# A change to a kernel

A Trainium2 kernel in Tile. Each change is traced through the code before it is run; then its result is given, and at the end why.

## The inputs

From the reference program:

~~~python
D_MODEL = 1024
BATCH = 1
SEQ = 512
DEPTH = 2
GRID_W = 64
CTX_LEN = 256
NORM_EPS = 1e-6
ROPE_THETA = 10000.0
RET_HEADS = 4
RET_DK = 128
RET_DV = 256
RET_CHUNK = 128
SWA_HEADS = 16
SWA_KV_HEADS = 2
SWA_HD = 64
WINDOW = 128
GA_HEADS = 8
GA_KV_HEADS = 2
GA_HD = 128
Q_BLOCK = 128
N_EXPERTS = 16
N_GROUPS = 4
EXPERTS_PER_GROUP = N_EXPERTS // N_GROUPS
TOP_K = 2
D_EXPERT = 512
MOE_BLOCK = 128
RET_QK = RET_HEADS * RET_DK
RET_V = RET_HEADS * RET_DV
SWA_Q = SWA_HEADS * SWA_HD
SWA_KV = SWA_KV_HEADS * SWA_HD
GA_Q = GA_HEADS * GA_HD
GA_KV = GA_KV_HEADS * GA_HD
SPLITS = (RET_QK, RET_QK, RET_V, RET_V, SWA_Q, SWA_KV, SWA_KV, GA_Q, GA_KV, GA_KV, D_MODEL, D_MODEL, D_MODEL)
D_IN = 2 * RET_QK + 2 * RET_V + SWA_Q + 2 * SWA_KV + GA_Q + 2 * GA_KV + 3 * D_MODEL
kernel_name = 'hybrid_retention_swa_gqa_moe_dit'
_drawn_inputs = setup_inputs
def setup_inputs(seed: int = 0) -> dict:
    key = jax.random.key(seed)
    ks = jax.random.split(key, 24)
    f32 = jnp.float32
    nrm = jax.random.normal
    def w(k, shape, fan_in, scale=1.0):
        return nrm(k, shape, f32) * (scale * fan_in ** -0.5)
    def gain(k, shape):
        return 1.0 + 0.02 * nrm(k, shape, f32)
    decay0 = jnp.log(2.0 ** (5.0 + jnp.arange(RET_HEADS, dtype=f32)) - 1.0)
    return {
        'x': nrm(ks[0], (BATCH, SEQ, D_MODEL), f32),
        'c': nrm(ks[1], (BATCH, D_MODEL), f32),
        'ctx': nrm(ks[2], (BATCH, CTX_LEN, D_MODEL), f32),
        'c_ctx': nrm(ks[3], (D_MODEL,), f32),
        'w_mod': w(ks[4], (DEPTH, D_MODEL, 6 * D_MODEL), D_MODEL, 0.5),
        'b_mod': 0.01 * nrm(ks[5], (DEPTH, 6 * D_MODEL), f32),
        'g_norm1': gain(ks[6], (DEPTH, D_MODEL)),
        'g_norm2': gain(ks[7], (DEPTH, D_MODEL)),
        'w_in': w(ks[8], (DEPTH, D_MODEL, D_IN), D_MODEL),
        'ret_decay_logit': decay0 + 0.1 * nrm(ks[9], (DEPTH, 2, RET_HEADS), f32),
        'swa_sink': 0.5 * nrm(ks[10], (DEPTH, SWA_HEADS), f32),
        'g_qnorm': gain(ks[11], (DEPTH, GA_HD)),
        'g_knorm': gain(ks[12], (DEPTH, GA_HD)),
        'w_br_ret': w(ks[13], (DEPTH, RET_V, D_MODEL), RET_V),
        'w_br_swa': w(ks[14], (DEPTH, SWA_Q, D_MODEL), SWA_Q),
        'w_br_ga': w(ks[15], (DEPTH, GA_Q, D_MODEL), GA_Q),
        'w_out': w(ks[16], (DEPTH, D_MODEL, D_MODEL), D_MODEL),
        'w_router': w(ks[17], (D_MODEL, N_EXPERTS), D_MODEL),
        'b_router': 0.01 * nrm(ks[18], (N_EXPERTS,), f32),
        'w_gate': w(ks[19], (DEPTH, N_EXPERTS, D_MODEL, D_EXPERT), D_MODEL),
        'w_up': w(ks[20], (DEPTH, N_EXPERTS, D_MODEL, D_EXPERT), D_MODEL),
        'w_down': w(ks[21], (DEPTH, N_EXPERTS, D_EXPERT, D_MODEL), D_EXPERT),
        'g_final': gain(ks[22], (D_MODEL,)),
    }
def setup_inputs(seed=0):
    import zlib
    import numpy as np
    out = dict(_drawn_inputs(seed))
    spreads = {}
    factors = {'g_norm1': 2.807, 'swa_sink': 64.0, 'g_qnorm': 5.292, 'g_knorm': 8.0, 'g_final': 7.955}
    for name, (base, spread) in spreads.items():
        noise = np.random.default_rng([zlib.crc32(name.encode()), seed]).standard_normal(out[name].shape)
        drawn = base * np.exp(spread * noise) if base else spread * noise
        out[name] = __import__('jax').numpy.asarray(drawn.astype(out[name].dtype))
    for name, factor in factors.items():
        out[name] = (out[name] * factor).astype(out[name].dtype)
    return out
~~~

## The kernel

This version passes the check below. Parts that the changes do not touch are left out, as marked.

~~~python
import math
from contextlib import ExitStack
import concourse.bass as bass
import concourse.tile as tile
from concourse import mybir
from concourse._compat import with_exitstack
F32 = mybir.dt.float32
F32R = mybir.dt.float32r
BF16 = mybir.dt.bfloat16
I32 = mybir.dt.int32
AF = mybir.ActivationFunctionType
OP = mybir.AluOpType
AX = mybir.AxisListType
D = 1024
NIMG, NCTX = 4, 2
NE = 16
# ... lines 17 to 21 left out
MW = 12
# ... lines 23 to 26 left out
class Weights:
# ... lines 28 to 31 left out
        self.live = {}
# ... lines 33 to 89 left out
    def pump(self, n=1, ahead=64):
        for _ in range(n):
            if self.made - self.taken >= ahead or not self.make():
                break
    def get(self):
# ... lines 95 to 98 left out
        c = self.chunks.pop(i)
# ... lines 100 to 112 left out
def tile_dit(ctx, tc, a, out):
# ... lines 114 to 127 left out
    def small(shape, dtype, name, bufs=1):
# ... lines 129 to 142 left out
    modd = {l: dram.tile([2, 6, D], F32, name=f"modd{l}") for l in range(2)}
# ... lines 144 to 149 left out
    xa = {l: dram.tile([6, 128, D], F32, name=f"xa{l}") for l in range(2)}
    xb = {0: dram.tile([6, 128, D], F32, name="xb0")}
    h2d = {l: dram.tile([(6 - 2 * l) * 128, D], F32, name=f"h2d{l}") for l in range(2)}
    yd = {l: dram.tile([2 * (6 - 2 * l) * 128, D], F32, name=f"yd{l}") for l in range(2)}
    tabd = {l: dram.tile([768 * NE, 4], I32, name=f"tabd{l}") for l in range(2)}
# ... lines 155 to 161 left out
    def moe_plan(l):
        seq = [("G", 0)]
        for e in range(NE):
            seq.append(("U", e))
            if e + 1 < NE:
                seq.append(("G", e + 1))
            seq.append(("D", e))
# ... lines 169 to 172 left out
    def mod_share(l):
        nm = 6 if l == 0 else 4
        total, slots = 4 * len(mod_blocks(l)), 3 * nm * 2
# ... lines 176 to 186 left out
    for kind, l, b in plan:
        how, ph = "split", 2 * l
        if kind == "br":
# ... lines 190 to 192 left out
            for m in range(6 if l == 0 else 4):
                specs.append((o_src(l, b, m), how, ph))
                for n in range(2):
                    if m == 0:
                        specs += [(a["w_br"][l, b, n][c], how, ph) for c in range(4)]
                    for _ in range(share.pop(0)):
                        specs.append((mod_chunks[l].pop(0), how, ph))
# ... lines 200 to 206 left out
        else:
            what, e = b
            srcs, how, ph = [a[{"G": "w_gate", "U": "w_up", "D": "w_down"}[what]][l, e]], "hold", 2 * l + 1
# ... lines 210 to 271 left out
    wr = small([128, 8, NE], F32, "wr")
    br = small([128, NE], F32, "br")
# ... lines 274 to 291 left out
    def late_consts():
        for t, n in ((c128, "c128"), (s128, "s128"), (c64, "c64"), (s64, "s64"), (wr, "w_router")):
            nc.sync.dma_start(t, a[n])
        nc.sync.dma_start(br, bc(a["b_router"], NE))
# ... lines 296 to 322 left out
    def mod_gen(l, n, pool, tag, w):
        v, half = divmod(n, 2)
        def row(name):
            return pool.tile([2, w], F32, tag=tag, name=f"{name}{l}_{n}")[:, 0:512]
# ... lines 327 to 336 left out
        for c in range(4):
            ch = ws.get()
            wh = ch.h.rearrange("p (k n) -> p k n", k=2)
            wl = ch.l.rearrange("p (k n) -> p k n", k=2)
# ... lines 341 to 345 left out
            ws.free(ch)
# ... lines 347 to 370 left out
    def mod_row(pool, tag, l, j, v, name):
        t = pool.tile([128, D], F32, tag=tag, name=name)
        nc.sync.dma_start(t, bc(modd[l][j, v, :], D))
# ... lines 374 to 379 left out
    def row_rstd(x, scratch):
        ss = small([128, 8], F32, "ss", bufs=4)
        nc.scalar.activation(scratch, x, AF.Square, accum_out=ss[:, 0:1])
        return rstd_of(ss[:, 0:1], D, 1)
# ... lines 384 to 393 left out
    hT = {}
    def eight(t):
        return t.rearrange("p (k t) -> p k t", k=8)
    def dense_block(nm, ms, stat, evac, n=512, cols=None, before=None):
# ... lines 398 to 400 left out
        for i, m in enumerate(ms):
# ... lines 402 to 405 left out
            ps = acc_tile(f"ps{nm}_{m}")
# ... lines 407 to 426 left out
    def wide_block(nm, ms, evac, stat=None, before=None, more=None):
        xc = None if stat else ws.get()
        chunks = []
        for i, m in enumerate(ms):
# ... lines 431 to 438 left out
            for n in range(2):
                ps = acc_tile(f"ps{nm}_{m}{n}")
# ... lines 441 to 462 left out
    def rope(dst, src, nh, hd, m, C, S, hp, shaped=False):
# ... lines 464 to 466 left out
        t2 = hp.tile([128, 512], F32, tag="hp", name="rope2")
# ... lines 468 to 471 left out
        d5 = t2[:, 0:w].rearrange("p (h a s q) -> p h a s q", h=nh, a=2, s=2)
# ... lines 473 to 476 left out
        if shaped:
            v1, v2 = (t[:, 0:w].rearrange("p (h d) -> p h d", h=nh) for t in (t1, t2))
        else:
            v1, v2 = t1[:, 0:w], t2[:, 0:w]
        nc.gpsimd.tensor_tensor(dst, v1, v2, op=OP.add)
    def mixer(l):
# ... lines 483 to 486 left out
        hp = att.enter_context(tc.tile_pool(name=f"hp{l}", bufs=HP))
# ... lines 488 to 494 left out
        def n1_load(m):
# ... lines 496 to 498 left out
            t = [p.tile([128, D], F32, tag="kv" if p is kv else "ot", name=f"n1{l}{m}{i}") for i, p in enumerate(pick)]
# ... lines 500 to 520 left out
        def n1_scale(m):
            if m < 6:
                nc.scalar.activation(pages[m][1], pages[m][0], AF.Copy, scale=rs.pop(m)[:, 0:1])
        def n1_put(m):
            if m >= 6:
                return
            x, t, y = pages.pop(m)
            ps = [oac_tile(f"h1t{l}_{m}{i}") for i in range(2)]
            for k in range(8):
                nc.tensor.transpose(ps[k // 4][:, k % 4 * 128:k % 4 * 128 + 128], t[:, k * 128:(k + 1) * 128], ident)
            hh = pool0.tile([128, D], F32R, tag="pg", name=f"hH{l}_{m}")
            hl = pool0.tile([128, D], F32R, tag="pg", name=f"hL{l}_{m}")
# ... lines 533 to 546 left out
            hT[l, m] = (eight(hh), eight(hl))
# ... lines 548 to 568 left out
        else:
# ... lines 570 to 573 left out
            for n, g in enumerate(gens):
                for _ in g:
# ... lines 576 to 672 left out
        def stat_h(m):
            return hT[l, m]
        def dense_gen():
            for kind, ll, b in mixer_plan(l):
# ... lines 677 to 683 left out
                elif b[0] == "R":
# ... lines 685 to 692 left out
        def pause(n):
            for _ in range(n):
                yield
        class Step:
# ... lines 697 to 704 left out
            def S(self, h):
# ... lines 706 to 710 left out
                nc.vector.reduce_max(st[:, 0, h:h + 1], s[:, 0:self.ns], axis=AX.X)
# ... lines 712 to 751 left out
        def ga_pre(g):
# ... lines 753 to 764 left out
            for m in range(0, 6, 2):
                if m == 0:
                    ld(4)
                tv = tl.pop(m).rearrange("p (m c d) -> p m c d", m=2, c=2)
# ... lines 769 to 806 left out
        def swa_pre():
# ... lines 808 to 819 left out
            for m in range(0, 6, 2):
                if m == 0:
                    ld(4)
                tv = tl.pop(m).rearrange("p (m c) -> p m c", m=2)
# ... lines 824 to 840 left out
        def swa_step(g, qt, quad):
# ... lines 842 to 850 left out
            def prep():
# ... lines 852 to 858 left out
                for x in range(2):
                    lo, hi = x * 64, x * 64 + 64
                    ol, oh = 64 - lo, 128 - lo
                    nc.scalar.copy(qs[lo:hi, :, x, :], pv4[lo:hi])
                    nc.vector.tensor_tensor(qs[ol:oh, :, x, :], pv4[lo:hi], qs[lo:hi, :, x, :].bitcast(F32),
                                            op=OP.subtract)
                qsh[g, qt] = qs
            def score(h, s):
# ... lines 867 to 885 left out
                lastb = {c0 // 512: i for i, (c0, _, _, _) in enumerate(ops)}
# ... lines 887 to 956 left out
        def ret_gen():
            ksc = 128.0 ** -0.5
            tl = {}
            def ld(h, m):
# ... lines 961 to 963 left out
                nc.sync.dma_start(t[:, c0:512], nat[l, f"R{h}"][m, :, c0:512])
# ... lines 965 to 997 left out
            for h in range(4):
                blk = f"R{h}"
# ... lines 1000 to 1015 left out
                for m in range(0, 6, 2):
# ... lines 1017 to 1022 left out
                    for i in range(2):
                        t = tl.pop((h, m + i))
# ... lines 1025 to 1040 left out
                for grp in range(2 if ctx_q else 1):
# ... lines 1042 to 1078 left out
                    if (grp == 1 or not ctx_q) and h < 3:
                        yield from need(*[(f"R{h + 1}", m) for m in range(6)])
# ... lines 1081 to 1100 left out
    def merge(l):
        st = ExitStack()
        bo = st.enter_context(tc.tile_pool(name=f"bo{l}", bufs=PG1))
        rt = st.enter_context(tc.tile_pool(name=f"rt{l}", bufs=1))
        nm = 6 if l == 0 else 4
        ms = list(range(nm))
        ws.set_pools(2 * l, [(raw_p, "raw", RAWB)], [(pool0, "pg", PG0)], [(raw_p, "raw", RAWB)], [])
        def page(name, dtype=F32):
            return bo.tile([128, D], dtype, tag="pg1", name=name)
        y = {m: page(f"y{l}_{m}") for m in ms}
# ... lines 1111 to 1122 left out
        at = [0]
        yT = {}
        def make_yT(m):
            ps = transpose8(y[m], f"yt{l}_{m}")
            hh = pool0.tile([128, D], F32R, tag="pg", name=f"yH{l}_{m}")
            hl = pool0.tile([128, D], F32R, tag="pg", name=f"yL{l}_{m}")
# ... lines 1129 to 1140 left out
        def more():
            for _ in range(share.pop(0)):
                yield next(mods)
        def branch_gen():
            for b in (2, 1, 0):
                def evac(m, n, ps, b=b):
# ... lines 1147 to 1156 left out
                    if n == 1:
                        gates.pop(items[i])
                        at[0] += 1
                def before(i, m, b=b):
                    if b == 2 and i == 1 and l == 0:
                        rows1.append(layer_rows(1))
                    if b == 1 and i == 0:
                        R.prepare()
                    for g in rows1:
                        next(g, None)
                    if b == 0 and i == nm - 1:
# ... lines 1168 to 1171 left out
        R = Router(tc, nc, rt, small, l, nm, tri, ones, br, oac_tile, tabd[l])
# ... lines 1173 to 1179 left out
        def load_x(m):
            if m < nm:
                xo[m] = page(f"xo{l}_{m}")
                nc.sync.dma_start(xo[m], x_src(m))
        def second(m):
            j = 1 if m >= NIMG else 0
            h = page(f"h2_{l}_{m}")
# ... lines 1187 to 1192 left out
            ps = transpose8(h, f"h2t{l}_{m}")
            hf = page(f"h2T{l}_{m}")
# ... lines 1195 to 1197 left out
            lo = oac_tile(f"lg{l}_{m}")
            for k in range(8):
                mm(lo[:, 0:NE], hf[:, k * 128:(k + 1) * 128], wr[:, k, :], k == 0, k == 7)
            yield from R.tile(m, lo)
# ... lines 1202 to 1210 left out
        def before_o(i, m):
# ... lines 1212 to 1220 left out
            if i < nm - 1:
# ... lines 1222 to 1231 left out
        R.finish()
        st.close()
        return R
    def moe(l, R):
        nm = 6 if l == 0 else 4
        T = nm * 128
        st = ExitStack()
        mw = st.enter_context(tc.tile_pool(name=f"mw{l}", bufs=MW))
        mx = st.enter_context(tc.tile_pool(name=f"mx{l}", bufs=2))
        ws.set_pools(2 * l + 1, [(raw_p, "raw", RAWB), (pool0, "pg", PG0)], [(mw, "mw", MW)],
                     [(raw_p, "raw", RAWB)], [(pool0, "pg", RING)])
        def gather(rec, e, t=None):
            if t is None:
                t = mx.tile([128, D], F32, tag="xg", name="xg")
            nc.gpsimd.indirect_dma_start(
                out=t, out_offset=None, in_=h2d[l],
                in_offset=bass.IndirectOffsetOnAxis(ap=rec[:, e, 0:1], axis=0))
            return t
        def x_parts():
            return mx.tile([128, D], F32R, tag="xH", name="xH"), mx.tile([128, D], F32R, tag="xL", name="xL")
        def X(t, to=None, ps=None):
            ps = transpose8(t, "xbt", ps)
            hh, hl = to or x_parts()
            split(hh, hl, ps)
            return eight(hh), eight(hl)
        def up_mm(ps, x, h, lo, k0, first, last):
            WH = h.rearrange("p (k n) -> p k n", k=2)
            WL = lo.rearrange("p (k n) -> p k n", k=2)
            for kk in range(2):
                k = k0 + kk
                mm3(ps, x[0][:, k, :], x[1][:, k, :], WH[:, kk, :], WL[:, kk, :], first and kk == 0, last and kk == 1)
        def hidT_tile():
            return mx.tile([128, 2, 4, 128], F32R, tag="hidT", name="hidT", bufs=1)
        def yo_tile():
            return mx.tile([128, D], F32, tag="yo", name="yo", bufs=1)
        def gs_tile():
            return mx.tile([128, 512], F32, tag="gs", name="gs")
        def hidden_T(hid, hp2=None, tp=None):
            tp = oac_tile("hidt") if tp is None else tp
            for k in range(4):
                nc.tensor.transpose(tp[:, k * 128:(k + 1) * 128], hid[:, k * 128:(k + 1) * 128], ident)
            hp2 = hidT_tile() if hp2 is None else hp2
            split(hp2[:, 0].rearrange("p k t -> p (k t)"), hp2[:, 1].rearrange("p k t -> p (k t)"), tp)
            return hp2
        def down_mm(ps, hT_, h, lo, k):
            for n in range(2):
                c = slice(n * 512, (n + 1) * 512)
                mm3(ps[:, c], hT_[:, 0, k, :], hT_[:, 1, k, :], h[:, c], lo[:, c], k == 0, k == 3)
        gt2row = None
        if l == 1:
            gt2row = mx.tile([128, D], F32, tag="gt2", name="gt2row", bufs=1)
            nc.sync.dma_start(gt2row, bc(modd[1][0, 5, :], D))
        def finish_block(ps, rec, e, yo=None):
            yo = yo_tile() if yo is None else yo
            w = rec[:, e, 2:3].bitcast(F32)
            if l == 0:
                nc.scalar.activation(yo, ps, AF.Copy, scale=w)
            else:
                nc.vector.scalar_tensor_tensor(yo, ps, w, gt2row, op0=OP.mult, op1=OP.mult)
            nc.gpsimd.indirect_dma_start(
                out=yd[l], out_offset=bass.IndirectOffsetOnAxis(ap=rec[:, e, 1:2], axis=0),
                in_=yo, in_offset=None, bounds_check=2 * T - 1, oob_is_err=False)
        rec = R.rec[:, 0]
        xg = {0: gather(rec, 0), 1: gather(rec, 1)}
        ws.limit = len(ws.specs)
        ws.load()
        ws.pump(LEAD, LEAD)
        xs = {0: X(xg.pop(0))}
        W = {}
        def chunk(e, what):
            ch = ws.get()
            W.setdefault(e, []).append(ch)
            return ch
        def used(ch, lead=LEAD):
            ws.pump(2, lead)
            ws.free(ch)
        def up_part(e, c, ps):
            ch = chunk(e, c)
            up_mm(ps, xs[e], ch.h, ch.l, 2 * c, c == 0, c == 3)
            used(ch)
        def silu(gp, gs=None):
# ... lines 1313 to 1333 stand in the diff
            for i in range(8):
                up_mm(gu[:, 512 * (i // 4):512 * (i // 4) + 512], x2, *made[i], 2 * (i % 4), i % 4 == 0, i % 4 == 3)
                if i == 3:
                    silu(gu[:, 0:512], t["gs"])
                make()
            nc.vector.tensor_tensor(t["gs"], t["gs"], gu[:, 512:1024], op=OP.mult)
            hidden_T(t["gs"], t["hT"], t["ht"])
            for k in range(4):
                down_mm(t["xy"], t["hT"], *made[8 + k], k)
                make()
            finish_block(t["xy"], rec, e, t["yo"])
        gp = acc_tile("g")
        for c in range(4):
# ... lines 1347 to 1356 stand in the diff
            hid = gs
            nc.vector.tensor_tensor(hid, gs, up, op=OP.mult)
            if e + 1 < NE:
                gp = acc_tile("g")
                up_part(e + 1, 0, gp)
                up_part(e + 1, 1, gp)
            hT_ = hidden_T(hid)
            if e + 1 < NE:
                up_part(e + 1, 2, gp)
                up_part(e + 1, 3, gp)
                gs = silu(gp)
            yp = att_tile("yps")
# ... lines 1369 to 1386 stand in the diff
            xs.pop(e)
        st.close()
    for l in range(2):
        ws.set_pools(2 * l, *mixer_pools)
        mixer(l)
        moe(l, merge(l))
    def page(name):
        return pool0.tile([128, D], F32, tag="pg", name=name)
    gf = page("gf")
    nc.sync.dma_start(gf, bc(a["g_final"], D))
    xt, y0, y1, rs = {}, {}, {}, {}
    for m in range(NIMG):
        xt[m] = page(f"cx{m}")
        nc.sync.dma_start(xt[m], xa[1][m])
    for m in range(NIMG):
        y0[m], y1[m] = page(f"cy{m}"), page(f"cz{m}")
        nc.sync.dma_start(y0[m], yd[1][m * 128:(m + 1) * 128, :])
        nc.sync.dma_start(y1[m], yd[1][512 + m * 128:512 + (m + 1) * 128, :])
    def last(m):
        nc.vector.scalar_tensor_tensor(xt[m], xt[m], rs[m][:, 0:1], gf, op0=OP.mult, op1=OP.mult)
        nc.sync.dma_start(out[0, m * 128:(m + 1) * 128, :], xt[m])
    for m in range(NIMG):
        nc.vector.tensor_tensor(xt[m], xt[m], y0[m], op=OP.add)
        nc.vector.tensor_tensor(xt[m], xt[m], y1[m], op=OP.add)
        rs[m] = row_rstd(xt[m], y0[m])
        if m:
            last(m - 1)
    last(NIMG - 1)
QUANTUM = {0: 2000, 1: 2150}
# ... lines 1416 to 1421 stand in the diff
        self.tri, self.ones, self.br = tri, ones, br
        self.oac_tile, self.tabd = oac_tile, tabd
        self.rec = small([128, 2, NE, 4], I32, "rec")
        self.nblk = small([128, NE], I32, "nblk")
        self.spacer = small([1, 1], F32, "spacer")
        self.scat = []
    def prepare(self):
        nc, nt, rt, l = self.nc, self.nt, self.rt, self.l
        T = nt * 128
        self.recs = rt.tile([128, 6, 2, 4], I32, name=f"recs{l}")
        nc.vector.memset(self.recs, 0)
        nc.gpsimd.iota(self.recs[:, 0:nt, :, 0], pattern=[[128, nt], [0, 2]], base=0, channel_multiplier=1)
        nc.gpsimd.iota(self.recs[:, 0:nt, :, 1], pattern=[[128, nt], [T, 2]], base=0, channel_multiplier=1)
        self.eidx = rt.tile([128, NE], F32, name=f"eidx{l}")
        nc.gpsimd.iota(self.eidx, pattern=[[1, NE]], base=0, channel_multiplier=0,
                       allow_small_or_imprecise_dtypes=True)
        self.before = rt.tile([128, 4, 4], F32, name=f"before{l}")
        nc.gpsimd.iota(self.before, pattern=[[1, 4], [-1, 4]], base=0, channel_multiplier=0,
                       allow_small_or_imprecise_dtypes=True)
        nc.vector.tensor_scalar(self.before, self.before, 0.0, None, op0=OP.is_gt)
        ini = rt.tile([128, 96, 4], I32, name=f"ini{l}")
        nc.vector.memset(ini, 0)
        nc.vector.memset(ini[:, :, 1], BIG)
        nc.sync.dma_start(self.tabd.rearrange("(p r) f -> p r f", p=128), ini)
        self.cum = rt.tile([128, 7, NE], BF16, name=f"cum{l}")
        self.cumf = rt.tile([128, 7, NE], F32, name=f"cumf{l}")
        nc.vector.memset(self.cumf[:, 0, :], 0.0)
        nc.vector.memset(self.cum[:, 0, :], 0.0)
        self.idx = rt.tile([128, 6, 2], I32, name=f"ridx{l}")
    def ranks(self, out, b, ng, n, tmp):
        nc = self.nc
        shape = [128, ng, n, n]
        other = b[:, :, None, :].to_broadcast(shape)
        own = b[:, :, :, None].to_broadcast(shape)
        t0, t1 = tmp
        nc.vector.tensor_tensor(t0, other, own, op=OP.is_equal)
        nc.vector.tensor_tensor(t0, t0, self.before[:, None, :, :].to_broadcast(shape), op=OP.mult)
        nc.vector.tensor_tensor(t1, other, own, op=OP.is_gt)
        nc.vector.tensor_tensor(t0, t0, t1, op=OP.add)
        nc.vector.reduce_sum(out, t0, axis=AX.X)
    def tile(self, m, lo):
        nc, rt, l = self.nc, self.rt, self.l
        tt = nc.vector.tensor_tensor
        stt = nc.vector.scalar_tensor_tensor
        w = rt.tile([128, 16, NE], F32, tag="rw", name=f"rw{l}_{m}", bufs=2)
        s = w[:, 0, :]
        nc.scalar.activation(s, lo[:, 0:NE], AF.Sigmoid)
        b = w[:, 1, :]
        tt(b, s, self.br, op=OP.add)
        b4 = b.rearrange("p (g e) -> p g e", e=4)
        t0 = w[:, 2:6, :].rearrange("p a (b c) -> p a b c", b=4)
        t1 = w[:, 6:10, :].rearrange("p a (b c) -> p a b c", b=4)
        rk = w[:, 10, :].rearrange("p (g e) -> p g e", e=4)
        self.ranks(rk, b4, 4, 4, (t0, t1))
        top = w[:, 11, :].rearrange("p (g e) -> p g e", e=4)
        stt(top, rk, 2.0, b4, op0=OP.is_lt, op1=OP.mult)
        gs = w[:, 12, 0:4]
        nc.vector.reduce_sum(gs, top, axis=AX.X)
        gr = w[:, 12, 4:8]
        self.ranks(gr[:, None, :], gs[:, None, :], 1, 4, (t0[:, 0:1], t1[:, 0:1]))
        sel = w[:, 12, 8:12]
        nc.vector.tensor_scalar(sel, gr, 0.0, None, op0=OP.is_equal)
        sel16 = sel[:, :, None].to_broadcast([128, 4, 4])
        M = w[:, 13:15, :]
        for j in range(2):
            stt(M[:, j, :].rearrange("p (g e) -> p g e", e=4), rk, float(j), sel16, op0=OP.is_equal, op1=OP.mult)
        bb = rt.tile([128, NE], BF16, tag="bb", name=f"bb{l}_{m}", bufs=2)
        tt(bb, M[:, 0, :], M[:, 1, :], op=OP.add)
        tt(self.cumf[:, m + 1, :], self.cumf[:, m, :], bb, op=OP.add)
        nc.vector.tensor_copy(self.cum[:, m + 1, :], self.cumf[:, m + 1, :])
        two = [128, 2, NE]
        tt(w[:, 2:4, :], M, s[:, None, :].to_broadcast(two), op=OP.mult)
        ww = w[:, 15, 0:4]
        nc.vector.reduce_sum(ww[:, 0:2], w[:, 2:4, :], axis=AX.X)
        tt(ww[:, 2:3], ww[:, 0:1], ww[:, 1:2], op=OP.add)
        nc.vector.reciprocal(ww[:, 3:4], ww[:, 2:3])
        wd = self.recs[:, m, :, 2:3].bitcast(F32)
        nc.vector.tensor_scalar(wd[:, :, 0], ww[:, 0:2], ww[:, 3:4], None, op0=OP.mult)
        yield
        ps = self.oac_tile(f"rk{l}_{m}")
        nc.tensor.matmul(ps[:, 0:NE], self.tri, bb, start=True, stop=False)
        nc.tensor.matmul(ps[:, 0:NE], self.ones, self.cum[:, m, :], start=False, stop=True)
        row = w[:, 4, :]
        stt(row, ps[:, 0:NE], float(NE), self.eidx, op0=OP.mult, op1=OP.add)
        tt(w[:, 6:8, :], M, row[:, None, :].to_broadcast(two), op=OP.mult)
        nc.vector.reduce_sum(w[:, 15, 4:6], w[:, 6:8, :], axis=AX.X)
# ... lines 1508 to 1517 left out
    def finish(self):
        nc, nt, rt = self.nc, self.nt, self.rt
        ps = self.oac_tile(f"cnt{self.l}")
        nc.tensor.matmul(ps[:, 0:NE], self.ones, self.cum[:, nt, :], start=True, stop=True)
        w = rt.tile([128, 2, NE], F32, name=f"cw{self.l}")
        nc.vector.memset(w[:, 1, :], 0.0)
        for b in range(nt):
            nc.vector.tensor_scalar(w[:, 0, :], ps[:, 0:NE], float(128 * b), None, op0=OP.is_gt)
            nc.vector.tensor_tensor(w[:, 1, :], w[:, 1, :], w[:, 0, :], op=OP.add)
        nc.vector.tensor_copy(self.nblk, w[:, 1, :])
        for b in range(2):
            nc.sync.dma_start(self.rec[:, b].rearrange("p e f -> p (e f)"),
                              self.tabd.rearrange("(s e) f -> s (e f)", e=NE)[b * 128:b * 128 + 128, :])
# ... lines 1531 to 1546 left out
    at = 0
# ... lines 1548 to 1621 left out
~~~

## The check

Each version is built for the chip and then run in the instruction-level simulator with its race detector on. The run must end, and the outputs must be finite and agree with the reference within bounds. A version can fail by a data race, a semaphore race, a deadlock, NaN or inf, wrong values, a read of memory that it has not written, or a refusal by the build. The simulator fills memory that was never written with NaN and refuses most reads of bytes that still belong to an earlier tile. Tile gives a tile its slot at its first write; tiles of one tag take their slots in the order in which the code first writes them, while other ready work may be reordered; a deadlock over slots is found when the kernel is built.

## Change 1, to the kernel above

~~~diff
--- before.py
+++ after.py
@@ -1313,21 +1313,21 @@
             gs = gs_tile() if gs is None else gs
             nc.scalar.activation(gs, gp, AF.Silu)
             return gs
-        def overflow_tiles():
+        def overflow_tiles(xg2):
             return dict(w=[[mw.tile([128, 1024], F32R, tag="mw", name=f"w2{i}{j}") for j in range(2)]
-                           for i in range(3)],
-                        xg=mx.tile([128, D], F32, tag="xg", name="xg2"), x=x_parts(), gs=gs_tile(), hT=hidT_tile(),
+                           for i in range(MW // 2 - LEAD + AFTER)],
+                        xg=xg2, x=x_parts(), gs=gs_tile(), hT=hidT_tile(),
                         yo=yo_tile(), gu=att_tile("gu2"), xy=att_tile("xy2"), ht=oac_tile("ht2"))
         def overflow(rec, e, We, t):
-            gather(rec, e, t["xg"])
             made = []
+            nw = len(t["w"])
             def make():
                 i = len(made)
                 if i < 12:
-                    h, lo = t["w"][i % 3]
+                    h, lo = t["w"][i % nw]
                     split(h, lo, We[i].raw)
                     made.append((h, lo))
-            for _ in range(3):
+            for _ in range(nw):
                 make()
             x2 = X(t["xg"], t["x"], t["xy"])
             gu = t["gu"]
@@ -1347,10 +1347,14 @@
             up_part(0, c, gp)
         gs = silu(gp)
         for e in range(NE):
+            if e + 1 < NE:
+                xs[e + 1] = X(xg.pop(e + 1))
             if e + 2 < NE:
                 xg[e + 2] = gather(rec, e + 2)
-            if e + 1 < NE:
-                xs[e + 1] = X(xg.pop(e + 1))
+            nb = nc.values_load(R.nblk[0:1, e:e + 1], min_val=0, max_val=nm)
+            xg2 = mx.tile([128, D], F32, tag="xg", name="xg2")
+            with tc.If(nb > 1):
+                gather(R.rec[:, 1], e, xg2)
             up = acc_tile("u")
             for c in range(4):
                 up_part(e, c, up)
@@ -1369,18 +1373,18 @@
             for k in range(4):
                 ch = chunk(e, 4 + k)
                 down_mm(yp, hT_, ch.h, ch.l, k)
-                used(ch, LEAD if k < 2 else LEAD - 2)
+                used(ch, min(LEAD, LEAD - AFTER + 3 - k))
             finish_block(yp, rec, e)
-            nb = nc.values_load(R.nblk[0:1, e:e + 1], min_val=0, max_val=nm)
             We = W.pop(e)
             with tc.If(nb > 1):
-                t2 = overflow_tiles()
+                t2 = overflow_tiles(xg2)
                 overflow(R.rec[:, 1], e, We, t2)
                 with tc.If(nb > 2):
                     with tc.For_i(2, nb) as b:
                         rec2 = mx.tile([128, NE, 4], I32, tag="rec2", name="rec2", bufs=1)
                         nc.sync.dma_start(rec2.rearrange("p e f -> p (e f)"),
                                           tabd[l].rearrange("(s e) f -> s (e f)", e=NE)[bass.ds(b * 128, 128), :])
+                        gather(rec2, e, xg2)
                         overflow(rec2, e, We, t2)
             for ch in We:
                 ws.free_raw(ch)
@@ -1416,6 +1420,7 @@
 HP = 13
 LEAD = 5
 FIRST = 14
+AFTER = 3
 class Router:
     def __init__(self, tc, nc, rt, small, l, nt, tri, ones, br, oac_tile, tabd):
         self.tc, self.nc, self.rt, self.l, self.nt = tc, nc, rt, l, nt
~~~

### Trace

1. Hunks in order.
 - Hunk 1: `overflow_tiles` takes `xg2`. Its weight list grows from 3 to `MW // 2 - LEAD + AFTER` pairs of tag `mw`. `overflow` no longer gathers, and its ring index becomes `i % nw`.
 - Hunk 2: `X(xg.pop(e + 1))` moves ahead of `gather(rec, e + 2)`. `nb` is loaded early, an `xg2` tile of tag `xg` appears, and a small `If` gathers into it.
 - Hunk 3: the pump lead in the down loop changes, the old `nb` load is removed, `xg2` is passed on, and the `For_i` body gets its own gather.
 - Hunk 4: `AFTER = 3`.

2. Names. `xg2` is created unconditionally in each trip, before both uses. `nb` is bound before the first `If`. `AFTER` is a module global and is read only when `tile_dit` runs, so its place below the function is harmless. `nw = len(t["w"])` precedes the nested `make`. `gather(rec, e, t)` with a tile given skips `if t is None`. No name is unbound.

3. Size of the weight list: 12 // 2 - 5 + 3 = 4 pairs, or 8 of the 12 `mw` slots. The question is whether the prefetched chunks leave 8 slots free at the overflow. `pump` stops when `made - taken >= ahead`. The steady count after an `up_part` is 5. The new leads `min(LEAD, LEAD - AFTER + 3 - k)` are min(5, 5 - k), so 5, 4, 3, 2.
 - k=0: `get` takes the count to 4, and the pump with lead 5 brings it back to 5.
 - k=1: 4, and lead 4 stops at once.
 - k=2: 3, stop.
 - k=3: 2, stop.

 Two pairs remain prefetched, which is at most 4 slots, and 4 + 8 = 12. The down chunks themselves have their last read in `down_mm`, before the `If`, so their slots come back without anything inside the `If`. The old numbers were leads 5, 5, 3, 3 and three pairs: 6 + 6 = 12. The sum fits.

4. Could the count be above 2 at k=3? It would need more than 5 ahead before k=0. Every shown pump in `moe` uses `LEAD` or less: `ws.pump(LEAD, LEAD)` and `used(ch)`. The `made` and `taken` bookkeeping inside `make` and `get` is left out, but the printed bound holds the count to 5. During an ordinary `used`, `pump` runs before `free`: 5 ahead plus the current chunk is 6 pairs, 12 slots, as before.

5. Recovery afterwards. In the next trip the first `up_part` does `get` (2 to 1), and `ws.pump(2, 5)` makes two, giving 3. The next gives 2, then 4, and the third 3, then 5. Each `get` therefore finds a made chunk, even with lead 2 left. The new splits need slots of the overflow weights, whose last readers lie in the `If` before them in the code. At e = 15 there are fewer specs, so the count only falls. No cycle appears.

6. Ring in `overflow` with nw = 4. The prologue makes entries 0 to 3. Trip i = 0 reads `made[0]`, then makes entry 4 in pair 0. Trip i = 3 makes entry 7 in pair 3. Trip i = 4 reads entry 4 and makes entry 8 in pair 0. Trip i = 7 makes entry 11 in pair 3. Each overwrite follows the `up_mm` of the same pair, and Tile orders that WAR. The down loop reads 8, 9, 10, 11 in pairs 0 to 3, and `make` does nothing at 12. With 3 pairs, entry 11 came in the down loop; now all twelve are ready earlier.

 `We[i]` is G for 0 to 3, U for 4 to 7 and D for 8 to 11, in the order that `chunk` appended them. Their `.raw` stays until `ws.free_raw(ch)`, below the `If`. Indices agree.

7. Slots of tag `xg`, `bufs=2`. First writes run: tokens 0, tokens 1, then per trip tokens e+2, then `xg2`.
 - Before the loop: token 0 in A, token 1 in B, and `X(xg.pop(0))` releases A.
 - e = 0: `X` of token 1 releases B, token 2 takes A, `xg2` takes B.
 - e = 1: the overflow of trip 0 has read B and `X` of token 2 releases A, so token 3 and `xg2` each have a slot.
 - e = 8: `X(9)` reads the gather of trip 7, and token 10 and `xg2` take the two slots.
 - e = 14: `X(15)`, no token gather, `xg2`.
 - e = 15: `xg2` only.

 With the old order of `gather` and `X`, three tiles would be live: token e+1, token e+2 and the previous `xg2`. The swap, `xs[e + 1] = X(xg.pop(e + 1))` first, closes that.

8. Tags `xH`, `xL`, two slots each. At trip e, `xs[e]` and `xs[e+1]` are live. `xs[e]` was last read in the U `up_part` calls, so the overflow's `x_parts` has a slot. In the next trip `X(e+2)` needs the overflow's slot, whose last reader precedes it. `gs`, `hidT` and `yo` are taken as before. PSUM tiles in the `If` are unchanged; `x2` still goes through `xy2`.

9. Is `xg2` written before each read? The first block's read is `X(t["xg"], ...)` under `tc.If(nb > 1)`. The write `gather(R.rec[:, 1], e, xg2)` stands under the same condition on the same value, with nothing changing `nblk` between, since `R.finish` wrote it earlier. So either both run or neither does. The write covers all 128 rows of D floats, since record indices default to 0 from `nc.vector.memset(ini, 0)`. Block b ≥ 2 gets `gather(rec2, e, xg2)` before its `overflow`, after the load of `rec2`. The data match the block.

10. Is the DMA into `xg2` ordered with the transposes in another `If`? The Trainium skill says that a DMA's data has landed only at the full semaphore count, so a wait is needed. Tile draws that wait from the tile's access history; the RAW edge is between the gather and `X`. The `For_i` gather has a WAR on the earlier transposes, equally tracked, and the loop's back edge is a full barrier.

11. Early `nb`: the register values stay live over the body of one trip and the next is loaded after. One more `If` per trip adds branches. The gather runs on GpSimd, SBUF and DRAM only, and is the legal indirect form. `h2d` is only read during `moe`. No tag, pool or buffer count grows, so space is unchanged.

12. Weighing. The riskiest new access is `X(t["xg"], ...)` on a tile filled in an earlier conditional block. The same `nb > 1` and Tile's RAW edge close it. The tightest budget is `mw`, with 4 + 8 = 12 slots, closed by the lead of 2 at k = 3. What remains is the builder's treatment of a tile that spans two `If` blocks. The forecast is that the version passes.

Verdict before the run: it passes the check (chance of passing: 84 in 100).

### Result

The version passed the check.

## Why change 1 passed

A near version deadlocked:

~~~text
DeadlockException: Deadlock detected!
Tile w200_12942 (needed by I-12941, BassTileConditionalBlock from kernel.py::1379) is waiting for a slot of tag 'mw' of pool 'mw0' (bufs=12); only 5 of that tag's slots are held (by wh200_12897, wh201_12910, wh202_12920, wl200_12898, wl201_12911), but this control-flow block can't start until as many are free as its body uses.
If the tiles on a line above must be live at the same time, raise bufs= for their tag or give some of them another tag.
  line 1624, in kernel: nc, feeds = build(_layout(_np, inputs))
  line 1618, in build: with _tile.TileContext(nc) as tc:
~~~

From that version to this one:

~~~diff
--- before.py
+++ after.py
@@ -1374,5 +1374,5 @@
                 ch = chunk(e, 4 + k)
                 down_mm(yp, hT_, ch.h, ch.l, k)
-                used(ch, LEAD if k < 2 else LEAD - AFTER)
+                used(ch, min(LEAD, LEAD - AFTER + 3 - k))
             finish_block(yp, rec, e)
             We = W.pop(e)
~~~

The tightest place is the `mw` tag. The overflow block's body uses four pairs, `MW // 2 - LEAD + AFTER` = 12 // 2 - 5 + 3 = 4, so 8 of the 12 slots, and the message states the deciding rule: "this control-flow block can't start until as many are free as its body uses". The prefetch may therefore hold at most two pairs, 4 slots, when the block starts.

`used(ch, min(LEAD, LEAD - AFTER + 3 - k))` gives leads 5, 4, 3, 2. Each `get` lowers the count by one and `pump` stops at the lead. From 5 the count goes 5, 4, 3, 2, and at most 4 + 8 = 12 fits.

The near version differs only there: `LEAD if k < 2 else LEAD - AFTER` gives 5, 5, 2, 2. A lead stops making chunks but cannot take back made ones, so the count goes 5, 5, 4, 3. Three pairs stay ahead, at most 6 slots; the message shows 5 held, and 5 + 8 = 13 exceeds 12. The message names three prefetched chunks: `wh200`, `wh201`, `wh202` with `wl200`, `wl201`. Five held already leave only 7; the third low part likely had no slot yet. Their readers come after the block in the code, and `tc.manual_schedule()` keeps each engine to the written order, so nothing could free them. The build found this, so no program existed for a chip.

The trace in hindsight. Step 3 decided it; its counts 5, 4, 3, 2 and 4 + 8 = 12 recount correctly.

Step 5 is false in "the count only falls": at e = 15 eight chunks remain to take with two made, so the count goes 2, 3, 4, 5 before falling. Whether later specs follow rests on left-out lines of `make`.

Step 7 is false in "three tiles would be live". In the old order the previous `xg2` has its last reader in the earlier trip's `If`, before `gather(rec, e + 2)`, so two are live and the swap is not what avoids a third (old order not run).

Step 12 is false in "closed by the lead of 2 at k = 3": the near version has lead 2 at k = 3 too and deadlocked. The leads that fall from k = 1 on close the budget.

The pass settles for the checker step 12's doubt about a tile that spans two `If` blocks.

To carry over. When a change enlarges the tiles a Tile conditional block takes from a tag shared with a prefetch, count the prefetched tiles step by step down to the block's start. A lower pump limit reduces the count only by one per `get`, so it must begin early enough.
